# A change to a kernel

A Trainium2 kernel in Tile. Each change is traced through the code before it is run; then its result is given, and at the end why.

## The inputs

From the reference program:

~~~python
D_MODEL = 2048
BATCH = 1
SEQ = 256
DEPTH = 1
EPS = 1e-6
D_MIX = 2 * D_MODEL
CONV_WIDTH = 4
LRU_WIDTH = D_MIX // 2
LRU_HEADS = 16
LRU_HEAD_DIM = LRU_WIDTH // LRU_HEADS
LRU_C = 8.0
SSD_WIDTH = D_MIX - LRU_WIDTH
SSD_HEAD_DIM = 64
SSD_HEADS = SSD_WIDTH // SSD_HEAD_DIM
SSD_GROUPS = 4
HEADS_PER_GROUP = SSD_HEADS // SSD_GROUPS
SSD_STATE = 128
SSD_CHUNK = 128
SSD_GN = SSD_GROUPS * SSD_STATE
XBC_WIDTH = SSD_WIDTH + 2 * SSD_GN
O_LRU_GATE = 0
O_LRU_X = O_LRU_GATE + LRU_WIDTH
O_SSD_Z = O_LRU_X + LRU_WIDTH
O_SSD_XBC = O_SSD_Z + SSD_WIDTH
O_SSD_DT = O_SSD_XBC + XBC_WIDTH
IN_WIDTH = O_SSD_DT + SSD_HEADS
PEER_HEADS = 8
PEER_KEYS = 128
PEER_EXPERTS = PEER_KEYS * PEER_KEYS
PEER_TOPK = 16
PEER_QDIM = 256
PEER_HALF = PEER_QDIM // 2
PEER_BLOCK = 128
kernel_name = "hybrid_rglru_ssd_peer_adaln"
~~~

The reference program's inputs, by name, type and shape:

~~~text
x: float32 [1, 256, 2048]
c: float32 [1, 2048]
w_ada: float32 [1, 2048, 12288]
b_ada: float32 [1, 12288]
norm1_g: float32 [1, 2048]
w_in: float32 [1, 2048, 9248]
lru_conv_w: float32 [1, 4, 2048]
lru_conv_b: float32 [1, 2048]
lru_w_a: float32 [1, 16, 128, 128]
lru_b_a: float32 [1, 16, 128]
lru_w_i: float32 [1, 16, 128, 128]
lru_b_i: float32 [1, 16, 128]
lru_lambda: float32 [1, 2048]
ssd_conv_w: float32 [1, 4, 3072]
ssd_conv_b: float32 [1, 3072]
ssd_dt_bias: float32 [1, 32]
ssd_a_log: float32 [1, 32]
ssd_d: float32 [1, 32]
ssd_norm_g: float32 [1, 2048]
w_out: float32 [1, 4096, 2048]
norm2_g: float32 [1, 2048]
peer_w_q: float32 [1, 2048, 2048]
peer_sub_keys: float32 [1, 8, 2, 128, 128]
peer_u: float32 [1, 16384, 2048]
peer_v: float32 [1, 16384, 2048]
final_norm_g: float32 [2048]
~~~

## The kernel

This version passes the check below. Parts that the changes do not touch are left out, as marked.

~~~python
import math
from contextlib import ExitStack
import concourse.bass as bass
import concourse.tile as tile
from concourse import mybir
from concourse._compat import with_exitstack
FT = mybir.dt.float32
FR = mybir.dt.float32r
F16 = mybir.dt.float16
F8 = mybir.dt.float8e4
U32 = mybir.dt.uint32
I32 = mybir.dt.int32
AF = mybir.ActivationFunctionType
OP = mybir.AluOpType
AX = mybir.AxisListType
T = 256
D = 2048
# ... lines 18 to 29 stand in the diff
SX = 80
GD = 3
RL = (4, 8, 12, 17, 18, 19, 20, 24)
ADA_SSD, ADA_LRU, ADA_OUT = 0.65, 1.1, 0.74
N0 = 12
NQ = 4
NG = 8
ETILES = [72]
for _g in range(4):
    ETILES += [64 + _g, 32 + 4 * _g, 68 + _g, 48 + 4 * _g, 33 + 4 * _g, 49 + 4 * _g, 50 + 4 * _g,
               34 + 4 * _g, 51 + 4 * _g, 35 + 4 * _g]
ETILES += [3, 16, 17, 18, 19, 20, 21, 22, 4, 5, 6, 7, 23]
for _g in range(2, 4):
    ETILES += [4 * _g + _i for _i in range(4)] + [16 + 4 * _g + _i for _i in range(4)]
for _n, _p in enumerate((3, 5, 7)):
    ETILES.insert(_p, _n)
KORDER = list(range(16, 32)) + list(range(16))
COLS = {}
_off = 0
for _n, _w in (("c", 16), ("b_ada", 96), ("g1", 16), ("g2", 16), ("lcw", 64), ("lcb", 16),
               ("lba", 16), ("lbi", 16), ("lam", 16), ("scw", 96), ("scb", 24), ("dtb", 1),
               ("alog", 1), ("dsk", 16), ("sng", 16)):
    COLS[_n] = (_off, _w)
    _off += _w
NCOL = _off
@with_exitstack
def hybrid_kernel(ctx, tc, xT, cols, w_ada, w_in, lru_w, w_o1, w_o2, w_q, keys, u_t, v_t, fng, out):
    nc = tc.nc
    pe, act, dve, pool, sp = nc.tensor, nc.scalar, nc.vector, nc.gpsimd, nc.sync
    ctx.enter_context(tc.manual_schedule())
    const = ctx.enter_context(tc.tile_pool(name="const", bufs=1))
    psum = ctx.enter_context(tc.tile_pool(name="psum", bufs=1, space=bass.MemoryType.PSUM))
    wp = ctx.enter_context(tc.tile_pool(name="wp", bufs=1))
    keep = ctx.enter_context(tc.tile_pool(name="keep", bufs=1))
    mixs = ExitStack()
    mix = mixs.enter_context(tc.tile_pool(name="mix", bufs=1))
    def bank(n):
        return psum.tile([128, 512], FT, name=f"b{n}")
    pair = keep.tile([128, 8, 256], FT, name="X01")
    def xbuf(i):
        return pair[:, 4 * i:4 * i + 4] if i < 2 else keep.tile([128, 4, 256], FT, name=f"X{i}")
    def bc(ap, *shape):
        return ap.to_broadcast(list(shape))
    cc = const.tile([128, NCOL], FT, name="cc")
    sp.dma_start(cc, cols)
    def col(name, i=0, n=1):
        o, w = COLS[name]
        return cc[:, o + i:o + i + n]
    ident = const.tile([128, 128], FT, name="ident")
    mask = mix.tile([128, 128], FT, name="mask")
    ones = const.tile([128, 128], FT, name="ones")
    epsc = const.tile([128, 48], FT, name="epsc")[:, 0:1]
    dve.memset(ones, 1.0)
    dve.memset(epsc, EPS)
    pool.affine_select(ident, ones, pattern=[[-1, 128]], compare_op=OP.is_equal, fill=0.0,
                       base=0, channel_multiplier=1)
    pool.affine_select(mask, ones, pattern=[[1, 128]], compare_op=OP.is_ge, fill=0.0,
                       base=0, channel_multiplier=-1)
    items = []
    for q in range(4):
        for n in range(0, N0, 2):
            items.append(w_in[n:n + 2, :, q * 512:(q + 1) * 512].rearrange("e p c -> p e c"))
    for n in range(N0, NE):
        for h in range(2):
            items.append(w_in[n][:, h * 1024:(h + 1) * 1024])
    korder = KORDER
    items.extend(w_o1[n] for n in range(32))
    items.extend(w_o2[d][:, q * 1024:(q + 1) * 1024] for d in range(8) for q in range(4))
    for q in range(4):
        for n in range(0, NQ, 2):
            items.append(w_q[n:n + 2, :, q * 512:(q + 1) * 512].rearrange("e p c -> p e c"))
    for e in range(NQ, 16):
        for h in range(2):
            items.append(w_q[e][:, h * 1024:(h + 1) * 1024])
    n_x = (len(items) + SX) // 4 * 4
    n_r = n_x + 4
    assert len(items) % 2 == 0
    for n in range(J1 // 4):
        for kp in range(8):
            if len(items) < n_r:
                items.append(u_t[4 * n:4 * n + 4, :, kp * 256:(kp + 1) * 256].rearrange("j p c -> p j c"))
            else:
                j, c = 4 * n + 2 * (kp % 2), kp // 2 * 512
                items.append(u_t[j:j + 2, :, c:c + 512].rearrange("j p c -> p j c"))
    n_alt = len(items)
    items.extend(u_t[J1 + jj][:, h * 1024:(h + 1) * 1024] for jj in range(JD) for h in range(2))
    items.extend(v_t[J1 + jj][:, h * 1024:(h + 1) * 1024] for h in range(2) for jj in range(JD))
# ... lines 117 to 119 left out
    def raw_slot(n):
# ... lines 121 to 123 left out
        if q == 2 and len(two8) < 3:
            two8.append(wp.tile([128, 2, 1024], FT, name="raw", tag="hl3"))
# ... lines 126 to 141 left out
    def issue_split():
        n = st["split"]
        if n < len(items) and (n < n_x + 3 or n - 3 < st["use"]):
# ... lines 145 to 153 left out
            los.append((o, r))
# ... lines 155 to 167 left out
    def defer(f, d=0):
        stages[d].append(f)
    def mid():
        fs = stages.pop(0)
        stages.append([])
# ... lines 173 to 195 left out
    def softplus(o, x, t):
# ... lines 197 to 203 left out
        for d in (11, 9, 7, 5, 3, 1):
            ops.append(lambda: dve.tensor_mul(t[2], t[2], t[1]))
            ops.append(lambda d=d: dve.tensor_scalar(t[2], t[2], 2.0 / d, None, op0=OP.add))
        ops.append(lambda: dve.tensor_mul(t[2], t[2], t[0]))
        ops.append(lambda: dve.scalar_tensor_tensor(o, x, 0.0, t[2], op0=OP.max, op1=OP.add))
# ... lines 209 to 347 left out
    def ada_step(slot):
# ... lines 349 to 361 left out
        if k == 15:
# ... lines 363 to 373 left out
            pedue.append((slot + 2, fin))
# ... lines 375 to 383 left out
    def conv(o, ps, w, bcol, after=None):
# ... lines 385 to 595 left out
    def lru_scan(b):
        def s1():
# ... lines 598 to 613 left out
        return [(None, s1, 0), (None, lambda: defer(s4, 1), 0)]
# ... lines 615 to 810 left out
    for d in range(8, 16):
# ... lines 812 to 834 left out
        if d == 8:
            bg.extend(x2_rows(tb, q) for q in range(2) for tb in range(2))
            bg2.extend((None, scaled(k), 0) for k in range(4))
            bg2.append((None, shift, 0))
# ... lines 839 to 926 left out
    pr = ctx.enter_context(tc.tile_pool(name="pr", bufs=1))
    tk = pr.tile([128, 8192], FT, name="tk")
    s1 = ctx.enter_context(tc.tile_pool(name="s1", bufs=1))
# ... lines 930 to 940 left out
    qT = pr.tile([128, 16, 256], FT, name="qT", tag="W0")
    kT = pr.tile([128, 16, 128], FT, name="kT", tag="W1")
# ... lines 943 to 948 left out
    for tb in range(2):
        a = s1.tile([128, 2128 if tb == 0 else 1800], FT, name=f"ts{tb}")
        TK.append(dict(v16=a[:, 0:256].rearrange("p (e k) -> p e k", e=16),
# ... lines 952 to 959 left out
    ohr = s1.tile([128, 2048], FT, name="ohr")
# ... lines 961 to 964 left out
    adga = ohr[:, 0:512]
    ohbs = [pairs(ohr[:, 512 + 8 * JD * i:512 + 8 * JD * (i + 1)].bitcast(F16), 2, JD) for i in range(3)]
    iota = ohr[:, 1664:1680]
    iT = ohr[:, 1680:1808].bitcast(F16)
    jT = ohr[:, 1808:1936].bitcast(F16)
    tcon = ohr[:, 1936:1968].bitcast(F16).rearrange("p (f a b) -> p f a b", f=2, a=2)
# ... lines 971 to 977 left out
    LV = tab[:, 512:512 + 8 * GL].bitcast(U32).rearrange("p (b g m) -> p b g m", b=2, g=4)
    LW = tab[:, 512 + 8 * GL:512 + 16 * GL].bitcast(U32).rearrange("p (b g m) -> p b g m", b=2, g=4)
    vx = pr.tile([128, D], FT, name="vx")
    S0 = pr.tile([128, D], FT, name="S0")
    lsm = pr.tile([128, 112], FT, name="lsm")
# ... lines 983 to 989 left out
    def list_tile():
        x = s1.tile([128, 2128], FT, name="lists", tag="ts0")
        LS["fld"] = x[:, 0:512].bitcast(F16).rearrange("p (f t) -> p f t", f=NF)
        LS["q16"], LS["m16"] = x[:, 512:640].bitcast(F16), x[:, 640:768].bitcast(F16)
        LS["ix"], LS["mx"] = (x[:, a:b].bitcast(F16).rearrange("p (i q) -> p i q", q=2)
                              for a, b in ((768, 896), (896, 896 + GL)))
        o = 896 + 32
        for i in range(2):
            LS["E", i] = pairs(x[:, o:o + 4 * GL].bitcast(F16), GL)
            o += 4 * GL
            LS["mv", i] = pairs(x[:, o:o + 4 * NF * GL].bitcast(F16), NF, GL)
            o += 4 * NF * GL
        assert o <= 2128 and GL <= 32
        LS["eg"] = [pairs(x[:, 928 + 4 * JD * i:928 + 4 * JD * (i + 1)].bitcast(F16), JD) for i in range(2)]
        for k, n in (("ix", 128), ("mx", GL)):
# ... lines 1005 to 1009 left out
    def gbank():
        gbk.append(gbk.pop(0))
# ... lines 1012 to 1050 left out
    def fin_steps():
# ... lines 1052 to 1108 left out
                e = tt[:, 0, s]
                act.activation(jT[:, s], p[:, 128:256], AF.Copy)
                act.activation(iT[:, s], p[:, 0:128], AF.Copy)
                act.activation(e, p[:, 0:128], AF.Copy)
                act.activation(gT[:, s], p[:, 256:384], AF.Copy)
                act.activation(fld[:, 2, s], p[:, 256:384], AF.Copy, scale=GSCALE)
                dve.scalar_tensor_tensor(eV[:, s], p[:, 128:256], 128.0, e, op0=OP.mult, op1=OP.add)
                dve.scalar_tensor_tensor(fld[:, 3, s], p[:, 256:384], GSCALE, fld[:, 2, s],
                                         op0=OP.mult, op1=OP.subtract)
            dve.tensor_scalar(V[0], jT, float(JA), None, op0=OP.is_lt)
            dve.tensor_scalar(V[2], jT, float(J1), None, op0=OP.is_lt)
            dve.tensor_tensor(V[1], V[2], V[0], op=OP.subtract)
            dve.memset(tt[:, 1], 1.0)
            dve.memset(tt[:, 1].rearrange("p (b t) -> p b t", t=32)[:, :, 0:1], 0.0)
        def p_pe():
            for i in range(2):
                P[i] = p = gbank()
                pe.matmul(p[:, 0:256], tri, V[i], start=True, stop=True)
                pe.matmul(p[:, 256:512], oneh, V[i], start=True, stop=True)
        def p_ew():
            for i in range(2):
                p, n, inc = P[i], tt[:, 2 + i], tt[:, 4 + i]
                act.activation(n, p[:, 256:512], AF.Copy)
                dve.tensor_tensor_scan(inc, tt[:, 1], n, 0.0, op0=OP.mult, op1=OP.add)
                dve.tensor_tensor(n, inc, n, op=OP.subtract)
                dve.tensor_tensor(tt[:, 6 + i], p[:, 0:256], n, op=OP.add)
            for f, x in enumerate((iT, jT)):
                v = lambda y: y.rearrange("p (b t) -> p b t", t=32)
                dve.tensor_tensor(v(LS["fld"][:, f]), v(x),
                                  bc(tcon[:, f].rearrange("p a b -> p (a b)")[:, None, :], 128, 8, 32), op=OP.add)
        def p_ew2():
            pa, pb, pos, pu = tt[:, 6], tt[:, 7], tt[:, 8], tt[:, 9].bitcast(U32)
            mu, qu, qf, x = tt[:, 10].bitcast(U32), tt[:, 11].bitcast(U32), tt[:, 12], tt[:, 13]
            dve.tensor_tensor(pos, pa, V[0], op=OP.mult)
            dve.scalar_tensor_tensor(x, pb, 128.0 * GA, V[1], op0=OP.add, op1=OP.mult)
            dve.tensor_tensor(pu, pos, x, op=OP.add)
            dve.tensor_scalar(mu, pu, 7, None, op0=OP.logical_shift_right)
            dve.tensor_scalar(qu, pu, 127, None, op0=OP.bitwise_and)
            dve.tensor_copy(LS["m16"], mu)
            dve.tensor_copy(qf, qu)
            dve.scalar_tensor_tensor(pos, pa, 128.0 * GA, V[0], op0=OP.is_ge, op1=OP.mult)
            dve.scalar_tensor_tensor(x, V[2], -1.0, pos, op0=OP.add, op1=OP.subtract)
            dve.scalar_tensor_tensor(LS["q16"], x, 1000.0, qf, op0=OP.mult, op1=OP.add)
            dve.scalar_tensor_tensor(x, pb, 128.0 * GB, V[1], op0=OP.is_ge, op1=OP.mult)
            dve.tensor_tensor(x, x, pos, op=OP.add)
        def p_ew3():
            dve.tensor_tensor(gT, gT, tt[:, 13], op=OP.mult)
            for i, g in enumerate((GA, GB)):
                dve.tensor_reduce(flag[:, 1 + i:2 + i], tt[:, 4 + i], axis=AX.X, op=OP.max)
                dve.tensor_scalar(flag[:, 3 + i:4 + i], flag[:, 1 + i:2 + i], 128.0 * g, None, op0=OP.is_gt)
            dve.tensor_tensor(flag[:, 0:1].bitcast(U32), flag[:, 3:4], flag[:, 4:5], op=OP.max)
        dec = [[(None, dec_a(tb, u), 1.0) for u in range(4)] + [(None, dec_b(tb), 1.3)] for tb in range(2)]
        return ([(None, soft, 1.8), (None, expo, 0.3)] + dec[0] + [(None, soft2, 1.2)] + dec[1]
                + [(None, None, 1.0), (t_pe, t_ew, 2.0), (None, None, 1.6), (p_pe, p_ew, 1.5), (None, p_ew2, 1.5)]
                + [(None, lambda: [prep() for _ in range(2)], 2.0), (None, None, 2.2)]), [(None, p_ew3, 1.0), (None, first_rows, 0)]
    def q_evac(e, p):
        if e < NQ:
            act.activation(qT[:, e, :], p, AF.Identity, bias=shq[:, e:e + 1])
            dve.tensor_add(qT[:, e, :], qT[:, e, :], pf[e // 2][:, (e % 2) * 256:(e % 2) * 256 + 256])
        else:
            halves(qT[:, e, :], p)
        if e % 4 == 3:
            bg.extend([(None, None, 1.6)] * (e == 3) + sub_steps(e // 4))
        if e == 15:
            f1, f2 = fin_steps()
            bg.extend(f1)
            bg.extend(l_step(0, n) for n in range(5))
            bg.extend(f2)
            bg.extend(l_step(0, n) for n in range(5, 16))
            bg.append((None, lambda: (l_dec(0), ready()), 2.0))
            bg.append((None, None, 1.5))
            bg.extend(l_step(1, n) for n in range(16))
            bg.append((None, lambda: (l_dec(1), sq.update(lists=False)), 2.0))
            bg.extend(g_step(n) for n in range(32))
    gt = {"n": 0, "ld": 0, "fin": 0}
    sq = {"n": 0, "it": 0, "w": 0, "g": 0, "gel": 0, "made": 0, "on": False, "lists": False, "stored": [False] * 2,
          "ready": False, "rows7": 0, "five": False, "last": -9, "all": 0}
    def gate2_load():
        n = gt["ld"]
        gt["ld"] += 1
# ... lines 1189 to 1195 stand in the diff
        q, k = divmod(n, 16)
        if n >= 64 or (k == 0 and gt["fin"] < q - 1):
            return
        while gt["ld"] < n + 6:
# ... lines 1200 to 1206 stand in the diff
        gt["n"] += 1
        if k == 15:
            a = gt["a"]
            P = {}
            def fin():
                gt["fin"] += 1
                P[0] = p = gbank()
                for i in range(4):
                    pe.matmul(p[:, i:i + 1], a[:, i * 128:(i + 1) * 128], ones[:, 0:1], start=True, stop=True)
            def add():
                dve.tensor_add(mod[:, 5, 4 * q:4 * q + 4], P[0][:, :4], col("b_ada", 80 + 4 * q, 4))
            pedue.append((gt["slot"] + 3, lambda: (fin(), defer(add))))
    for e in range(NQ):
        defer(lambda e=e: q_evac(e, pq[e // 2][:, (e % 2) * 256:(e % 2) * 256 + 256]), e // 2)
    for e in range(NQ, 16):
        p = bank((4, 5, 2)[(e - NQ) % 3])
        tile_h2(p, 1.5, first=4 if e == NQ else 0)
        defer(lambda e=e, p=p: q_evac(e, p))
        if e == 14:
            for _ in range(5):
                gate2_load()
    Wt = []
    gpend, gw, lb = [], [], {}
    chunks = [(b, n) for b in range(2) for n in range(16)] + [(None, n) for n in range(32)]
    oq = [0]
    def prep():
        k = oq[0]
        oq[0] += 1
        tb, n = chunks[k]
        a = ohs[:, k % 4]
        s = slice(n * NG, (n + 1) * NG) if tb is None else slice(tb * 128 + n * NG, tb * 128 + (n + 1) * NG)
        def v(x):
            return x[:, s].rearrange("p (t q) -> p t q", q=2)[:, :, None, :]
        if tb is None:
            x, y, e, o, f, ey = iT, jT, LS["eg"][n % 2], ohbs[n % 3], (2, 3), LS["ix"][:, J1:]
        else:
            x, y, e, o, f, ey = LS["q16"], LS["m16"], LS["E", n % 2], LS["mv", n % 2], range(NF), LS["mx"]
        w = e.shape[2]
        dve.tensor_tensor(a, bc(LS["ix"][:, None], 128, NG // 2, 128, 2), bc(v(x), 128, NG // 2, 128, 2),
                          op=OP.is_equal)
        dve.tensor_tensor(e, bc(ey[:, None], 128, NG // 2, w, 2), bc(v(y), 128, NG // 2, w, 2), op=OP.is_equal)
        for i, k in enumerate(f):
            dve.tensor_tensor(o[:, :, i], e, bc(v(LS["fld"][:, k]), 128, NG // 2, w, 2), op=OP.mult)
        gpend.append((a, o))
    def l_step(tb, n):
        def l_pe():
            a, o = gpend.pop(0)
            if n == 0:
                lb[tb] = bank(3)[:, :4 * NF * GL].rearrange("p (b f) -> p b f", b=4)
            for t in range(NG):
                pe.matmul(lb[tb][:, n // 4], a[:, t // 2, :, t % 2],
                          o[:, t // 2, :, :, t % 2].rearrange("p f m -> p (f m)"),
                          start=(n % 4 == 0 and t == 0), stop=(n % 4 == 3 and t == NG - 1), skip_group_check=True)
        def l_ew():
            if n < 14:
                prep()
            elif tb == 0:
                prep()
            elif n == 15:
                for _ in range(3):
                    prep()
# ... lines 1268 to 1274 stand in the diff
        u0, u1, t0, t1 = (r(i) for i in range(4))
        i0, j0, e, x = u0, u1, r(2, False), r(3, False)
        dve.tensor_copy(u0, p[:, :, 0])
        dve.tensor_copy(u1, p[:, :, 1])
        act.activation(LG[:, tb], p[:, :, 2], AF.Copy)
        dve.tensor_scalar(t0, u0, 7, None, op0=OP.logical_shift_right)
        dve.tensor_scalar(i0, u0, 127, None, op0=OP.bitwise_and)
        dve.tensor_scalar(t1, u1, 7, None, op0=OP.logical_shift_right)
        dve.tensor_scalar(j0, u1, 127, None, op0=OP.bitwise_and)
        dve.scalar_tensor_tensor(LC[:, tb], t1, 16.0, t0, op0=OP.mult, op1=OP.add)
        dve.scalar_tensor_tensor(e, j0, 128.0, i0, op0=OP.mult, op1=OP.add)
        dve.tensor_scalar(x, LC[:, tb], 1.0, float(1 << 22), op0=OP.is_lt, op1=OP.mult)
        dve.tensor_tensor(e, e, x, op=OP.add)
        dve.tensor_copy(LV[:, tb], e)
        for i, (a, b, x1, o) in enumerate(((0, GA, EA, 0), (GA, GL, EB, EA))):
            dve.scalar_tensor_tensor(x[:, :, a:b], LC[:, tb, :, a:b], float(x1), e[:, :, a:b], op0=OP.mult, op1=OP.add)
            dve.scalar_tensor_tensor(LW[:, tb, :, a:b], x[:, :, a:b], float((128 * tb - 32) * x1 - o),
                                     bc(cg[:, i, :, None], 128, 4, b - a), op0=OP.add, op1=OP.add)
        dve.tensor_tensor(LG[:, tb], p[:, :, 3], LG[:, tb], op=OP.add)
    def g_step(n):
        def g_pe():
            if not Wt:
                Wt.extend(pr.tile([128, JD // 2, 256], FT, name="Wt", tag=f"W{b}") for b in range(2))
            a, o = gpend.pop(0)
            pv = gbank()[:, :NG * 2 * JD].rearrange("p (t s j) -> p t s j", t=NG, s=2)
            for t in range(NG):
                pe.matmul(pv[:, t].rearrange("p s j -> p (s j)"), a[:, t // 2, :, t % 2],
                          o[:, t // 2, :, :, t % 2].rearrange("p s j -> p (s j)"), start=True, stop=True)
            W = [(Wt[b][:, :, n * NG:(n + 1) * NG].rearrange("p j t -> p t j"),
                  pv[:, :, :, b * JD // 2:(b + 1) * JD // 2]) for b in range(2)]
            for w, p in W:
                act.activation(w, p[:, :, 0], AF.Copy, scale=1.0 / GSCALE)
            gw.append(W)
        def g_ew():
            for w, p in gw.pop(0):
                dve.scalar_tensor_tensor(w, p[:, :, 1], 1.0 / GSCALE, w, op0=OP.mult, op1=OP.add)
            if n < 29:
                prep()
        return g_pe, g_ew, 1.2
    dram = ctx.enter_context(tc.tile_pool(name="ad", bufs=1, space=bass.MemoryType.DRAM))
    ads2 = [dram.tile([T, x], FT, name=f"ad{i}") for i, x in enumerate((EA, EB))]
    g2d = dram.tile([1, D], FT, name="g2d")
    qb = [None]
    def u_quad(n, pay):
        if qb[0] is None and sq["rows7"]:
            x = (2 * n) % 3
            qb[0] = [(x, 3), ((x + 1) % 3, (x + 2) % 3)]
        ps = [bank(x) for x in (qb[0][n % 2] if qb[0] else ((2 * n) % 3, (2 * n + 1) % 3))]
        for kp in range(8):
            w = take().rearrange("p s (j k i) -> p s j k i", j=4, k=2)
            for kk, tb in ((0, 0), (1, 0), (0, 1), (1, 1)):
                    k = 2 * kp + kk
                    o = ps[tb].rearrange("p (j i) -> p j i", j=4)
                    hh, hl_ = (h2[:, k, i, tb * 128:(tb + 1) * 128] for i in range(2))
                    pe.matmul(o, hh, w[:, 0, :, kk], start=(k == 0), stop=False)
                    pe.matmul(o, hl_, w[:, 0, :, kk], start=False, stop=False)
                    pe.matmul(o, hh, w[:, 1, :, kk], start=False, stop=(k == 15))
            if kp == 7:
                t = keep.tile([128, 2, 512], FT, name="X2")
                for tb in range(2):
                    act.activation(t[:, tb], ps[tb], AF.Copy)
                def store():
                    a, j = (ads2[0], n) if 4 * n < JA else (ads2[1], n - JA // 4)
                    act.dma_start(
                        a[:, j * 512:(j + 1) * 512].rearrange("(b p) e -> p b e", b=2), t)
                    if n == JA // 4 - 1:
                        sq["stored"][0] = True
                    elif n == J1 // 4 - 1:
                        sq["seam"] = sq["tk"] + 4
                defer(store)
            issue_split()
            mid()
            bg_pay(pay)
            it = 8 * n + kp
            sq["at"] = it
            pe_due(it)
            gt["slot"] = it
            if it < 48 or it % 2 == 0:
                gate2_tick()
            if sq["five"] and gt["n"] == 64:
                sq["five"] = False
                add_row(vx)
                if sq["ready"]:
                    v_feed(1)
            if sq["ready"] and not sq["on"] and sq["stored"][0] and gt["n"] == 64 and not pedue:
                open_sparse()
            if sq["on"] and not (bg or bg2 or any(stages)) and sq["rows7"] < 9:
                sq["rows7"] += 1
                if sq["rows7"] == 1:
                    add_row(s1.tile([128, D], FT, name="vq5", tag="ohr"))
# ... lines 1365 to 1370 left out
    Wz = pr.tile([128, NW, 4, 32], FT, name="Wz")
    LG = pr.tile([128, 2, 4, GL], FT, name="LG")
    LC = pr.tile([128, 2, 4, GL], FT, name="LC")
    pool.memset(wA, 0.0)
    quads = ([(0, m) for m in range(GA)] + [(1, m) for m in range(GL)] + [(0, m) for m in range(GA, GL)])
    free, buf, wt, rt, mt = [], {}, {}, {}, {}
    def add_row(x):
        pool.memset(x, 0.0)
        free.append(x)
# ... lines 1380 to 1391 left out
    def w_feed(k=99):
        while k and sq["w"] < 4 * min(NQD, sq["n"] + 4):
# ... lines 1394 to 1396 left out
            i = int(m >= GA)
# ... lines 1398 to 1411 left out
            a, z = wA[:, 4 * (q % 8):4 * (q % 8) + 4], Wz[:, q % NW]
            dve.scalar_tensor_tensor(a, a, 1.0 / GSCALE, LG[:, tb, :, m], op0=OP.mult, op1=OP.mult)
            dve.tensor_tensor(z, z, bc(a[:, :, None], 128, 4, 32), op=OP.mult)
        q = sq["gel"]
        if q >= NQD or q > sq["n"] + 1 or sq["w"] < 4 * q + 4 or sq["it"] < wt[q] + (5 if q == 0 else 6):
            return
        sq["gel"] += 1
        wt[q] = sq["it"]
        tb, m = quads[q]
        a, z = wA[:, 4 * (q % 8):4 * (q % 8) + 4], Wz[:, q % NW]
        act.activation(a, a, AF.Gelu_apprx_tanh)
        dve.tensor_tensor(z, bc(iotac[:, None, :], 128, 4, 32), bc(LC[:, tb, :, m, None], 128, 4, 32),
                          op=OP.is_equal)
    def v_quad(q):
        tb, m = quads[q]
        a, b = (0, GA) if tb == 0 and m < GA else (GA, GL) if tb == 0 else (0, GL)
        if m == a:
            for c in range(4):
                sb[c] = bank(4 + c)
        for c in range(4):
            for g in range(4):
                pe.matmul(sb[c][32 * g:32 * g + 32, :], Wz[:, q % NW, g], buf[4 * q + g][:, c * 512:(c + 1) * 512],
                          start=(m == a), stop=(m == b - 1), skip_group_check=True)
        free.extend(buf.pop(4 * q + g) for g in range(4))
        if m == b - 1:
            if b == GA or tb == 1:
                for c in range(4):
                    act.activation((R["t"][:, 1] if tb else S0)[:, c * 512:(c + 1) * 512], sb[c], AF.Copy)
            else:
                for c in range(4):
                    merge(tb, c, sb[c])
    def sparse():
        q = sq["n"]
        if q >= NQD:
            return
        while sq["made"] <= q:
            sq["it"] += 6
            w_feed()
            w_make()
        sq["n"] += 1
        w_feed(1)
        v_quad(q)
        for g in range(4):
            w_feed(1)
            v_feed(1)
    def first_rows():
        for x in range(4):
            add_row(tk[:, x * D:(x + 1) * D])
        add_row(s1.tile([128, D], FT, name="vq4", tag="ts1"))
        sq["five"] = True
    def ready():
        sq["ready"] = True
        v_feed(6)
    def open_sparse():
        gbk[:] = [3]
        a = 8 * NU - sq["at"] - 1
        sq.update(on=True, a=a, all=a + 4 * JD)
        w_feed(4)
    def tick():
        if not sq["on"]:
            return
        sq["it"] += 1
        sq["tk"] = n = sq.get("tk", 0) + 1
        if n == sq.get("seam"):
            sq["stored"][1] = True
        v_feed()
        w_feed((4 if n < sq.get("seam", 999) or n > sq["seam"] + 8 else 2) if n > 8 else 1)
        w_make()
        q, a = sq["n"], sq["a"] + 12
        due = 1 + (2 * GA - 1) * (n - 6) // (a - 6) if n <= a else 2 * GA + (NQD - 2 - 2 * GA) * (n - a) // (sq["all"] - a)
        if (q < due and n >= sq["last"] + 2 and sq["made"] > q and sq["g"] >= 4 * q + 4
                and sq["it"] >= max(rt[q] + 3, mt[q] + 2)):
            sq["last"] = n
            sparse()
    Wl, ob, sb, R = {}, {}, {}, {}
    xt, xw = [], []
    vq = [(h, jj) for h in range(2) for jj in range(JD)]
    vst = {"q": 0}
    def u_slot(jj):
        p = bank(jj % 2)
# ... lines 1492 to 1498 stand in the diff
            def gelu():
                act.activation(t, t, AF.Gelu_apprx_tanh)
                defer(lambda: dve.tensor_tensor(w, w, t, op=OP.mult))
            defer(gelu)
        defer(ev)
    def wsplit():
        n = vst["q"]
        if n < len(vq):
            h, jj = vq[n]
            b, r = divmod(jj, JD // 2)
            if n == 0:
                xw.append(keep.tile([128, 2, 2, 256], FR, name="X2"))
            t = xw[0][:, n % 2]
            split_to(t[:, 0], t[:, 1], Wt[b][:, r, :])
            Wl[h, jj] = t
            vst["q"] += 1
    def v_slot(h, jj):
        if jj == 0:
            for n in range(4):
                ob[n] = bank((n + 2) % 4)
        if (h, jj) not in Wl:
            wsplit()
        wsplit()
        w = Wl[h, jj]
        v = take()
        for tb in range(2):
            s = slice(tb * 128, (tb + 1) * 128)
            for i, k in ((0, 0), (1, 0), (0, 1)):
                for c in range(2):
                    pe.matmul(ob[tb * 2 + c], w[:, i, s], v[:, k, c * 512:(c + 1) * 512],
                              start=(jj == 0 and (i, k) == (0, 0)), stop=(jj == JD - 1 and k == 1))
        if jj == JD - 1:
            for tb in (1, 0):
                for c in range(2):
                    merge(tb, 2 * h + c, ob[tb * 2 + c])
        issue_split()
        mid()
    rf = const.tile([128, 2, 5], FT, name="rf")
    def rows_load(n):
        if n == 0:
            sp.dma_start(R["t"][:, 2], x2d[128:256, :])
        elif n == 1:
            sp.dma_start(R["t"][:, 3], bass.AP(tensor=g2d.tensor, offset=g2d.offset, ap=[[0, 128], [1, D]]))
        elif n == 2:
            sp.dma_start(R["t"][:, 0], x2d[:128, :])
        elif n < 7:
            s = slice((n - 3) * 512, (n - 2) * 512)
            for y, x, g in ((1, R["t"][:, 1], 2), (0, S0, 0)):
                dve.tensor_tensor(x[:, s], x[:, s], R["t"][:, 3, s], op=OP.mult)
                dve.tensor_tensor(R["t"][:, y, s], R["t"][:, g, s], x[:, s], op=OP.add)
        else:
            sp.dma_start(R["t"][:, 2], bass.AP(tensor=fng.tensor, offset=fng.offset, ap=[[0, 128], [1, D]]))
    def merge(tb, c, ps):
        s = slice(c * 512, (c + 1) * 512)
        dve.tensor_tensor(ps, ps, R["t"][:, 3, s], op=OP.mult)
        a = R["t"][:, tb, s]
        dve.tensor_tensor(a, a, ps, op=OP.add)
        R[tb, c] = R.get((tb, c), tb) + 1
        if R[tb, c] == 2:
            act.activation(ps, a, AF.Square, accum_out=rf[:, tb, c:c + 1])
            if c < 2 and tb == 0:
                pool.tensor_tensor(a, a, R["t"][:, 2, s], op=OP.mult)
    def final(tb):
        a, fn, rows = R["t"][:, tb], R["t"][:, 2], out[tb * 128:(tb + 1) * 128, :]
        for c in range(2 * tb):
            s = slice(c * 512, (c + 1) * 512)
            dve.tensor_tensor(a[:, s], a[:, s], fn[:, s], op=OP.mult)
        q = rf[:, tb, 4:5]
        dve.tensor_reduce(q, rf[:, tb, 0:4], axis=AX.X, op=OP.add)
        act.activation(q, q, AF.Sqrt, scale=1.0 / D, bias=epsc)
        dve.reciprocal(q, q)
        for c in (2, 3):
            s = slice(c * 512, (c + 1) * 512)
            dve.scalar_tensor_tensor(a[:, s], a[:, s], q, fn[:, s], op0=OP.mult, op1=OP.mult)
            if c == 2:
                act.activation(a[:, :1024], a[:, :1024], AF.Copy, scale=q)
                sp.dma_start(rows[:, :1024], a[:, :1024])
            sp.dma_start(rows[:, s], a[:, s])
    NU = J1 // 4
    for n in range(NU):
        if n == 1:
            gbk[:] = [6, 7, 4, 5]
        u_quad(n, 1.0)
        if n == NU - 1:
            bg_flush()
# ... lines 1584 to 1590 stand in the diff
        u_slot(jj)
    mid()
    mid()
    mid()
# ... lines 1595 to 1601 stand in the diff
        sp.dma_start(g2, bass.AP(tensor=g2d.tensor, offset=g2d.offset, ap=[[0, 128], [1, D]]))
        for tb in range(2):
            sp.dma_start(rt_[:, tb], x2d[128 * tb:128 * tb + 128, :])
        dve.memset(x, 0.0)
        dve.memset(sl, 0.0)
        for tb in range(2):
            b = [bank(c) for c in range(4)]
            for t in range(128):
                g, m = divmod(t, 32)
                k = 128 * tb + t
                dve.tensor_copy(ef, eV[:, k:k + 1])
                dve.tensor_scalar(oa, ef, float(EA), float(1 << 22), op0=OP.is_ge, op1=OP.mult)
                dve.scalar_tensor_tensor(ew[0], ef, float(k * EA), oa, op0=OP.add, op1=OP.add)
                dve.tensor_scalar(oa, oa, -1.0, float((1 << 22) + k * EB - EA), op0=OP.mult, op1=OP.add)
                dve.tensor_tensor(ew[1], oa, ef, op=OP.add)
                for i in range(2):
                    pool.indirect_dma_start(w, None, adf[i], bass.IndirectOffsetOnAxis(ap=ew[i], axis=0),
                                            bounds_check=T * (EA, EB)[i] - 1, oob_is_err=False)
                pool.indirect_dma_start(x, None, vf, bass.IndirectOffsetOnAxis(ap=eV[:, k:k + 1], axis=0),
                                        bounds_check=E1 - 1, oob_is_err=False)
                act.activation(w, w, AF.Gelu_apprx_tanh)
                dve.tensor_tensor(z[:, 32:33], w, gT[:, k:k + 1], op=OP.mult)
                for c in range(4):
                    pe.matmul(b[c][32 * g:32 * g + 32, :], z[:, 32 - m:64 - m], x[:, c * 512:(c + 1) * 512],
                              start=(m == 0), stop=(m == 31), skip_group_check=True)
            for c in range(4):
                s = slice(c * 512, (c + 1) * 512)
                dve.tensor_tensor(b[c], b[c], g2[:, s], op=OP.mult)
                dve.tensor_tensor(rt_[:, tb, s], rt_[:, tb, s], b[c], op=OP.add)
            sp.dma_start(x2d[128 * tb:128 * tb + 128, :], rt_[:, tb])
    wsplit()
    R["t"] = keep.tile([128, 4, D], FT, name="H")
    rv = nc.values_load(flag[0:1, 0:1].bitcast(U32), min_val=0, max_val=1,
                        skip_runtime_bounds_check_because="the comparison gives 0 or 1")
    tc.mark_branch_hint_location("spill", hint="LikelyTaken", engines=[
        mybir.EngineType.PE, mybir.EngineType.DVE, mybir.EngineType.Activation, mybir.EngineType.Pool, mybir.EngineType.SP])
    with tc.If(rv > 0, label="spill"):
        spill()
    for h in range(2):
        for jj in range(JD):
            v_slot(h, jj)
            if h == 0 and jj in RL:
                rows_load(RL.index(jj))
            tick()
    while sq["n"] < NQD - 1:
        tick()
        sparse()
    mid()
    mid()
    while sq["made"] < NQD:
        sq["it"] += 6
        w_feed()
        w_make()
    final(1)
    sparse()
    final(0)
def _layout(inp):
    import numpy as np
    def a(n):
        return np.asarray(inp[n])
    def colmaj(v):
        v = np.asarray(v)
        return v.reshape(-1, 128).T
    def pad128(v):
        o = np.zeros((128, 1), np.float32)
        o[:v.shape[0], 0] = v
        return o
    C = np.ascontiguousarray
    f = {}
    f["xT"] = C(a("x")[0].T.reshape(16, 128, T).transpose(1, 0, 2))
    b_ada = a("b_ada")[0].reshape(6, D)
    secs = (1, 0, 2, 4, 3, 5)
    conv = lambda w: w.T.reshape(-1, 128, 4).transpose(1, 0, 2).reshape(128, -1)
    parts = {
        "c": colmaj(a("c")[0]),
        "b_ada": np.concatenate([colmaj(b_ada[s]) for s in secs], 1),
        "g1": colmaj(a("norm1_g")[0]), "g2": colmaj(a("norm2_g")[0]),
        "lcw": conv(a("lru_conv_w")[0]), "lcb": colmaj(a("lru_conv_b")[0]),
        "lba": a("lru_b_a")[0].T, "lbi": a("lru_b_i")[0].T, "lam": colmaj(a("lru_lambda")[0]),
        "scw": conv(a("ssd_conv_w")[0]), "scb": colmaj(a("ssd_conv_b")[0]),
# ... lines 1682 to 1716 left out
~~~

## The check

Each version is built for the chip and then run in the instruction-level simulator with its race detector on. The run must end, and the outputs must be finite and agree with the reference within bounds. A version can fail by a data race, a semaphore race, a deadlock, NaN or inf, wrong values, a read of memory that it has not written, or a refusal by the build. The simulator fills memory that was never written with NaN and refuses most reads of bytes that still belong to an earlier tile. Tile gives a tile its slot at its first write; tiles of one tag take their slots in the order in which the code first writes them, while other ready work may be reordered; a deadlock over slots is found when the kernel is built.

## Change 1, to the kernel above

~~~diff
--- before.py
+++ after.py
@@ -18,12 +18,12 @@
 KD = D // 128
 EPS = 1e-6
 NE = 73
-JD = 28
+JD = 32
 J1 = 128 - JD
 E1 = J1 * 128
 GSCALE = 4096.0
 JA = 44
-GA, GB = 12, 15
+GA, GB = 12, 14
 GL = GA + GB
 NQD = 2 * GL
 NF = 4
@@ -1189,7 +1189,7 @@
         if n < 64:
             q, k = divmod(n, 16)
             i = n % 6
-            gt[n] = vx[:, i * 512:(i + 1) * 512] if i < 2 else S0[:, (i - 2) * 512:(i - 1) * 512]
+            gt[n] = vx[:, i * 512:(i + 1) * 512] if i < 4 else S0[:, (i - 4) * 512:(i - 3) * 512]
             sp.dma_start(gt[n], w_ada[k * 128:(k + 1) * 128, 5 * D + q * 512:5 * D + (q + 1) * 512])
     def gate2_tick():
         n = gt["n"]
@@ -1200,7 +1200,7 @@
             gate2_load()
         w = gt.pop(n)
         if k == 0:
-            gt["a"] = pr.tile([128, 512], FT, name="adgx", tag="xt") if q % 2 else adga
+            gt["a"] = S0[:, 1024:1536] if q % 2 else adga
             dve.tensor_scalar(gt["a"], w, cact[:, 0:1], None, op0=OP.mult)
         else:
             dve.scalar_tensor_tensor(gt["a"], w, cact[:, k:k + 1], gt["a"], op0=OP.mult, op1=OP.add)
@@ -1268,7 +1268,7 @@
         return l_pe, l_ew, 1.2
     def l_dec(tb):
         p = lb[tb].rearrange("p b (f m) -> p b f m", f=NF)
-        w = ohr[:, 1184:1184 + 16 * GL]
+        w = ohr[:, 0:16 * GL]
         def r(i, u=True):
             y = w[:, 4 * GL * i:4 * GL * (i + 1)]
             return (y.bitcast(U32) if u else y).rearrange("p (g m) -> p g m", g=4)
@@ -1492,7 +1492,7 @@
         tile_h2(p, after=tick)
         def ev():
             if not xt:
-                xt.append(pr.tile([128, 2, 256], FT, name="xt"))
+                xt.append(s1.tile([128, 2, 256], FT, name="xt", tag="ts0"))
             t = xt[0][:, jj % 2]
             halves(t, p)
             w = Wt[jj // (JD // 2)][:, jj % (JD // 2), :]
@@ -1584,7 +1584,7 @@
             assert gt["n"] == 64 and not pedue and len(gpend) == 0 and sq["rows7"] > 6
             g2p = gbank()[:16, :128]
             pe.transpose(g2p, mod[:, 5], ident)
-            g2r = pr.tile([128, 512], FT, name="g2r", tag="xt")[:16, :128]
+            g2r = s1.tile([128, 512], FT, name="g2r", tag="ts0")[:16, :128]
             act.activation(g2r, g2p, AF.Copy)
             sp.dma_start(g2d.rearrange("o (k p) -> (o k) p", p=128), g2r)
     for jj in range(JD):
@@ -1595,7 +1595,7 @@
     def spill():
         rt_ = R["t"]
         x, g2 = rt_[:, 2], rt_[:, 3]
-        sl = pr.tile([128, 512], FT, name="sl", tag="xt")
+        sl = s1.tile([128, 512], FT, name="sl", tag="ts0")
         z, w = sl[:, 0:64], sl[:, 64:65]
         ew = [sl[:, 65 + i:66 + i].bitcast(U32) for i in range(2)]
         ef, oa = sl[:, 67:68], sl[:, 68:69]
~~~

### Trace

**Step 1. Hunks.**
- Constants: JD 28→32, so J1 = 96, E1 = 12288, NU = 24. GB 15→14, so GL = 26, NQD = 52. Touches items, Wt, `ohbs`, LS, LG/LC, PSUM widths and schedule counts.
- `gate2_load`: ring slots 0–3 in vx, 4–5 in S0[0:1024].
- `gate2_tick`: the odd-q accumulator moves from tag xt to S0[1024:1536].
- `l_dec`: scratch moves from ohr[1184:] to ohr[0:416].
- xt, g2r and sl move from pool pr, tag xt, to pool s1, tag ts0.

**Step 2. Widths with JD = 32.** `ohbs` take 8*32 = 256 floats each: 512–768, 768–1024, 1024–1280. `iota` begins at 1664, so they fit. Each holds 512 fp16, which is 2·8·32. In g_pe, `gbank()[:, :NG * 2 * JD]` is 8·2·32 = 512 fp32, exactly one 2 KiB bank; the Trainium skill limits one matmul output to one bank, and each matmul here writes only 64 columns. Wt is [128,16,256]; `b * JD // 2` gives 0–16 and 16–32, matching.

**Step 3. Widths with GL = 26.** `lb` is 4·4·26 = 416 columns of one bank, each matmul writing 104. In `list_tile`, o = 928 + 2·(104 + 416) = 1968, below 2128, and GL ≤ 32. `eg` spans 928–1056 and 1056–1184, over E0 and mv0. Could a g-phase `prep` overwrite mv before it is read? Preps number 2 up front, 16 in tb 0 and 14 in tb 1, which is 32. The first g prep is in `elif n == 15`, in l_ew, after that step's l_pe issued the last matmuls. The tracked write follows those reads.

**Step 4. Space.** W0 stays at 4096 floats, set by qT. W1 grows from 3584 to 4096 floats, +2048 bytes. Tag xt leaves pr, −2048 bytes. LG and LC shrink by 32 bytes each. ts0 already holds 2128 floats and gains nothing wider than 512. No growth overall.

**Step 5. List capacity.** For 32 tokens there are 4096 pairs. Columns 44–95 expect 52/128·4096 = 1664 against 14·128 = 1792. Before it was 1792 against 1920, the same margin. An overflow sets `flag` and takes `spill`, whose bounds use E1 and EB. A slip here costs time rather than values.

**Step 6. Gate ring.** n = 0..3 fill all of vx, n = 4, 5 fill S0[0:512] and S0[512:1024], and n = 6 returns to vx[0:512]. At tick n, `while gt["ld"] < n + 6` loads at most n+5, whose slot was consumed at tick n−1. In the middle, n = 32 is slot 2, vx[1024:1536]. The last, n = 63, is slot 3. The accumulator S0[1024:1536] touches no slot.

Does `add_row(vx)` zero something still needed? It runs at `gt["n"] == 64`, when all 64 weights have been read in code order; the final sum then lives in S0, which the memset does not touch. S0's next writer is quad 11 of the sparse part, and `open_sparse` requires `not pedue`, so the last fin has been issued. For q = 1 and q = 3, the test `gt["fin"] < q - 1` holds n = 48 until two fins are done. Whether another view lies in vx[1024:] is in the lines left out (983 to 989).

**Step 7. l_dec over adga.** ohr[0:416] lies inside adga = ohr[0:512]. Can l_dec(0) run while q = 0 or q = 2 accumulates? Ticks run every slot up to 47, so q = 2 takes roughly slots 32–47 and its fin is due at slot 50.

The bg queue after e == 15: f1 costs 1.8+0.3+5.3+1.2+5.3, then 1+2+1.6+1.5+1.5+2+2.2, total 25.7. Five l_steps add 6, f2 adds 1, and eleven l_steps add 13.2: 45.9 before l_dec(0), behind `sub_steps(3)` queued in the same call. At pay 1.0 a slot, l_dec(0) comes at 46 plus the cost of sub_steps(3) and leftovers. Only about 5 is needed for safety. sub_steps is left out, but it is a quarter of the score and top-k work. Safety is likely, not proved by print. A clobber would be ordered and would show as wrong values.

l_dec(1) is some 23 later. `ohbs`, already holding g data by then, start at 512, so the new place avoids them; the old start 1184 would have hit the third buffer, and 1280 + 416 = 1696 would have cut into iT at 1680. vq5 takes tag ohr only once bg is empty, after both decodes.

**Step 8. Tag ts0.** First writes in order: ts0, lists, g2r, xt, sl. Does g2r wait on something later in code? The last printed LS access is a `prep`; bg_flush and `len(gpend) == 0` precede g2r. g2r's reader is the DMA issued next on sp. xt's first write is in the first deferred `ev`; the three `mid()` drain ev, gelu and the multiply before sl. Views used later (eV, gT, LC, LG, Wz) are not in the printed `list_tile`. Lines 1365 to 1370 could give another tile this tag; the printed rows use ts1, ohr, vx and tk. On the printed lines no cycle forms.

**Step 9. Schedule counts.** The assert needs `sq["rows7"] > 6` by slot 191. bg after e == 15 is 45.9 + 3.5 + 19.2 + 2 + 38.4 = 109 plus sub_steps leftovers, so about 75 of leftovers still fit. The limit moved 8 slots earlier; room seems ample.

Is R["t"][:,1] written before `rows_load(3)` at h = 0, jj = 17? It is written by quad 12 + 26 − 1 = 37. With two ticks a u_slot, as `all = a + 4 * JD` implies, 64 + 17 = 81 ticks have passed after the u quads, which end at tick a + 1: 70 past a + 12. due = 24 + 26·70//116 = 39; quad 37 became due at 63 (26·63//116 = 14). Seven ticks of slack with one quad per 4.5 ticks, against eight before. Feeding conditions are partly unseen but the rate is slower than before, so this probably holds. RL's last entry, 24, is below 32; merges start at jj = 31, after fng is loaded.

**Step 10. Streams.** J1 = 96 divides by 4, so 192 u items and 64 + 64 alternates; u_quad takes 24·8, u_slot and v_slot 64 in all each side of `n_alt`. The item count stays even. JA//4 = 11, and the seam is at n = 23 = NU − 1. The slot choice in raw_slot is left out.

**Step 11. Weighing.** No printed line fails. The riskiest new access is l_dec's scratch over adga; the bg queue order and its 45.9 of cost ahead of l_dec(0) close it, given any sizeable sub_steps. Next come a possible hidden user of ts0 and the seven-tick slack on R["t"][:,1]. The forecast is that the version will pass.

Verdict before the run: it passes the check (chance of passing: 66 in 100).

### Result

The version passed the check. It also gave the right result on a Trainium2 chip.

## Why change 1 passed

A near version produced NaN or inf:

~~~text
NonfiniteError: ohr_7794 has 1152 nan elements, 0.87890625%
~~~

From that version to this one:

~~~diff
--- before.py
+++ after.py
@@ -1269,5 +1269,5 @@
     def l_dec(tb):
         p = lb[tb].rearrange("p b (f m) -> p b f m", f=NF)
-        w = ohr[:, 1280:1280 + 16 * GL]
+        w = ohr[:, 0:16 * GL]
         def r(i, u=True):
             y = w[:, 4 * GL * i:4 * GL * (i + 1)]
~~~

The riskiest change is the scratch of `l_dec`. With JD = 32 the three `ohbs` buffers fill ohr[512:1280], and with GL = 26 the scratch needs 16·26 = 416 floats. The passing line `w = ohr[:, 0:16 * GL]` puts it below 512, inside `adga`. The queue order lets the even-q gate sums finish first (likely: the cost of `sub_steps` is not printed).

The near version starts the scratch at 1280, which clears `ohbs` but ends at 1696. That covers `iota` (1664 to 1680) and the first 16 floats of `iT` (from 1680), which are 32 fp16 indices, tokens 0 to 31. The overwriting bytes are the last 16 floats of `r(3)`, where `t1` and then `x` are stored.

A g-phase `prep` reads 8 tokens of `iT`, each broadcast over 128 columns: 128·8·128 = 131072 elements. The message's 1152 at 0.87890625% gives that same total, and 1152 = 9·128, so nine fp16 reinterpretations were NaN. The reader is likely this `prep`, and the clobber likely `l_dec(0)`, because g preps 0 to 2 come before `l_dec(1)`. The write and the read are ordered accesses to one tile, so no race appears. The rule comes from the code's slice bounds.

The trace in hindsight. Step 7 decided it: it computed "1280 + 416 = 1696 would have cut into iT at 1680", which is the near version's fault, and it checked the new place against `ohbs` and `adga`.

Step 10 is false in "64 in all each side of `n_alt`": `n_alt` is taken before both `items.extend` calls, so all 64 u and all 64 v items lie after it.

Steps 6, 7, 8, 9 and 10 rest partly on left-out lines: other views of vx, the cost of `sub_steps`, other users of ts0, the feeding conditions and `raw_slot`. The pass settles these for the checked run: no clobber of `adga`, no slot cycle on ts0, and the seven-tick slack before `rows_load(3)` holds.

To carry over. When a resize moves a scratch slice inside a hand-partitioned tile, recompute both its start and its end against every neighbouring view with the new constants, and check which of those views are still to be read when the scratch is written.
